# A change to a kernel

A Trainium2 kernel in raw Bass. Each change is traced through the code before it is run; then its result is given, and at the end why.

## The inputs

From the reference program:

~~~python
D_MODEL = 1024
BATCH = 1
SEQ = 512
DEPTH = 2
DA_HEADS = 4
DA_QK_DIM = 64
DA_V_DIM = 2 * DA_QK_DIM
DA_QK_WIDTH = DA_HEADS * 2 * DA_QK_DIM
DA_WIDTH = DA_HEADS * DA_V_DIM
ROPE_THETA = 500000.0
ROT_DIM = DA_QK_DIM // 4
Q_BLOCK = 128
HG_HEADS = 4
HG_K_DIM = 128
HG_V_DIM = 128
HG_K_WIDTH = HG_HEADS * HG_K_DIM
HG_V_WIDTH = HG_HEADS * HG_V_DIM
HG_CHUNK = 64
FFN_HIDDEN = -(-8 * D_MODEL // (3 * 256)) * 256
NORM_EPS = 1e-6
IN_SIZES = (DA_QK_WIDTH, DA_QK_WIDTH, DA_WIDTH,
            HG_K_WIDTH, HG_K_WIDTH, HG_K_WIDTH, HG_V_WIDTH, HG_V_WIDTH,
            D_MODEL, D_MODEL)
IN_WIDTH = sum(IN_SIZES)
D_MIX = D_MODEL
HEAD_DIM = 64
D_SC = D_MIX // 4
D_ATT = D_MIX // 2
D_CC = D_MIX // 4
N_Q_HEADS = D_ATT // HEAD_DIM
N_KV_HEADS = 2
GQA_GROUP = N_Q_HEADS // N_KV_HEADS
SC_WIDTH = 3
CC_WIDTH = 31
WINDOW = 128
BLOCK = 128
ROPE_THETA_2 = 10000.0
D_FF = 2816
LN_EPS = 1e-5
ALPHA = (2.0 * DEPTH) ** 0.25
BETA = (8.0 * DEPTH) ** -0.25
def setup_inputs(seed=0):
    out = dict(first_inputs(seed))
    for name, value in second_inputs(seed + 1).items():
        if name != "x":
            out[name + "_2"] = value
    return out
def setup_inputs(seed=0):
    import zlib
    import numpy as np
    out = dict(_drawn_inputs(seed))
    spreads = {}
    factors = {'da_norm': 4.342,
     'hg_norm': 6.102,
     'ffn_norm': 2.739,
     'attn_sink_2': 8.0,
     'cc_conv_b_2': 8.0,
     'cc_ln_g_2': 8.0,
     'cc_ln_b_2': 8.0}
    for name, (base, spread) in spreads.items():
        noise = np.random.default_rng([zlib.crc32(name.encode()), seed]).standard_normal(out[name].shape)
        drawn = base * np.exp(spread * noise) if base else spread * noise
        out[name] = __import__('jax').numpy.asarray(drawn.astype(out[name].dtype))
    for name, factor in factors.items():
        out[name] = (out[name] * factor).astype(out[name].dtype)
    return out
~~~

## The kernel

This version passes the check below. Parts that the changes do not touch are left out, as marked.

~~~python
import math
from contextlib import ExitStack
import numpy as np
import concourse.bass as bass
from concourse import mybir
FP = mybir.dt.float32
FR = mybir.dt.float32r
BF = mybir.dt.bfloat16
U8 = mybir.dt.uint8
I32 = mybir.dt.int32
ALU = mybir.AluOpType
ACT = mybir.ActivationFunctionType
AX = mybir.AxisListType
# ... lines 14 to 25 stand in the diff
BIG = 1e30
PCOL = {}
_n = 0
for _name, _k in (("attn_norm", 16), ("ffn_norm", 16), ("final_norm", 8), ("da_norm", 8), ("hg_norm", 8),
                  ("lb", 16), ("ln1", 32), ("ln2", 32), ("ln3", 32), ("sc_w", 12), ("cc_w", 124), ("cc_b", 4), ("cc_g", 4), ("cc_lb", 4),
# ... lines 31 to 54 left out
class Queue:
    def __init__(self, sem, lat=60.0):
        self.sem = sem
# ... lines 58 to 61 left out
    def do(self, fn, *after, sig=True, cost=70.0):
        waits = {}
        for s, v in flat(after):
            self.clock = max(self.clock, s.t[v])
            if self.seen.get(s, 0) < v:
                self.seen[s] = v
                waits[s] = v
        self.clock += cost
        self.ops.append((list(waits.items()), fn, self.sem if sig else None, 1))
        if sig:
            self.sem.n += 1
            self.sem.t[self.sem.n] = self.clock + self.lat
            return (self.sem, self.sem.n)
        return None
    def dma(self, out, in_, sem, *after):
        n = 1
        for d in out.shape:
            n *= d
        self.do(lambda e: e.dma_start(out, in_), *after, sig=False, cost=n * 4 / 350.0)
        w, fn, _, _ = self.ops[-1]
        self.ops[-1] = (w, fn, sem, 16)
        sem.n += 16
        sem.t[sem.n] = self.clock + 2000.0
        return (sem, sem.n)
    def last(self):
        return (self.sem, self.sem.n)
    def emit(self, e):
        for waits, fn, sem, inc in self.ops:
# ... lines 90 to 92 left out
            if sem is not None:
                ins.then_inc(sem.h, inc)
class Buf:
    def __init__(self, ap, free=None):
        self.ap = ap
        self.free = free if free is not None else []
class Ring:
    def __init__(self, bufs):
        self.all = list(bufs)
        self.q = list(bufs)
    def pop(self):
        b = min(self.q, key=lambda b: when(b.free))
        self.q.remove(b)
        return b
    def get(self):
        while not self.q:
            yield None
        return self.pop()
    def get2(self):
        while len(self.q) < 2:
            yield None
        return self.pop(), self.pop()
    def put(self, buf, *toks):
        buf.free = list(toks)
        self.q.append(buf)
    def renew(self, toks):
        assert len(self.q) == len(self.all), "a buffer is still out"
        for b in self.q:
            b.free = list(toks)
# ... lines 122 to 124 left out
        self.th = [None] * len(hi)
        self.tl = [None] * len(lo)
# ... lines 127 to 134 left out
def build_program(nc, a, stop=None):
    ctx = ExitStack()
    with ctx:
        P = Prog()
        nsem = [0]
        def sem():
            nsem[0] += 1
            return Sem(ctx.enter_context(nc.semaphore(f"s{nsem[0]}")))
        PE, AC, DV, PO = Queue(sem(), 200.0), Queue(sem()), Queue(sem()), Queue(sem())
        SP = Queue(sem())
        base = BASE
        names = [0]
        def at(off, cols, dt=FP, name=None):
            names[0] += 1
            t = nc.alloc_sbuf_tensor_at(f"{name or 'm'}_{names[0]}", [128, cols], dt, offset=base + off)
            return t
        KB = 1024
        off = [0]
        def take(nbytes):
            o = off[0]
            off[0] += (nbytes + 31) // 32 * 32
            assert off[0] <= LIMIT - base, (off[0], LIMIT - base)
            return o
        def here(cols, dt=FP, size=4, name=None):
            return at(take(cols * size), cols, dt, name)
# ... lines 160 to 166 stand in the diff
        nsink = here(16, name="nsink")
        M_off = take(8 * 1024)
        R = here(512, name="R")
        msk = here(7 * 128, U8, 1, name="msk")
        lbt = here(40, name="lbt")
# ... lines 172 to 182 stand in the diff
        wlo = [here(1024, FR, name="wlo") for _ in range(NR)]
        X_off = take(16 * KB)
        X = [at(X_off + 2 * KB * k, 512, name="X") for k in range(8)]
        Hh = [here(512, FR, name="Hh") for _ in range(8)]
        Hl = [here(512, FR, name="Hl") for _ in range(8)]
# ... lines 188 to 190 left out
        def big(kb, cols, dt=FP, size=4, name=None):
            o = int(kb * KB)
            assert o + cols * size <= BIGSZ, (name, kb, BIGSZ / KB)
            return at(B0 + o, cols, dt, name)
        ps = [ctx.enter_context(nc.psum_tensor(f"ps{i}", [128, 512], FP)) for i in range(8)]
        banks = Ring([Buf(ps[i]) for i in range(8)])
        def bank():
            while len(banks.q) < NS.reserve:
                yield None
            b = banks.pop()
            if when(b.free) > PE.clock:
                yield b.free
            return b
        def fence():
            return [PE.last(), AC.last(), DV.last(), PO.last()]
# ... lines 206 to 213 left out
        def act(out, in_, func, *after, bias=0.0, scale=1.0, accum=None):
            want = ACT_SET.get(func)
            n = cols_of(out)
            cost = 0.834 * n + (52 if in_psum(in_) else 93) + (93 if accum is not None else 0)
            if not isinstance(bias, float) or not isinstance(scale, float):
                cost += 93
            if want is not None and cur_set[0] != want:
                cur_set[0] = want
                AC.do(lambda e: e.preload_act_table_set(want), sig=False, cost=1283)
            if accum is None:
                return AC.do(lambda e: e.activation(out, in_, func, bias=bias, scale=scale), *after, cost=cost)
            return AC.do(lambda e: e.activation(out, in_, func, bias=bias, scale=scale, accum_out=accum), *after,
                         cost=cost)
        def tt(out, x, y, op, *after, q=None):
            n = cols_of(out)
            return (q or DV).do(lambda e: e.tensor_tensor(out, x, y, op), *after,
                                cost=68 + n * (2.26 if q is PO else 1.042))
        def ts(out, x, s1, s2, o1, o2, *after, q=None):
            n = cols_of(out)
            cost = 68 + n * (1.18 if q is PO else 1.042 if in_psum(x) else 0.521)
            if s2 is None:
                return (q or DV).do(lambda e: e.tensor_scalar(out, x, s1, None, o1), *after, cost=cost)
            return (q or DV).do(lambda e: e.tensor_scalar(out, x, s1, s2, o1, o2), *after, cost=cost)
        def stt(out, x, s, y, o1, o2, *after):
            n = cols_of(out)
            return DV.do(lambda e: e.scalar_tensor_tensor(out=out, in0=x, scalar=s, in1=y, op0=o1, op1=o2), *after,
                         cost=68 + 1.16 * n)
        def copy(out, x, *after):
            return DV.do(lambda e: e.tensor_copy(out, x), *after,
                         cost=68 + cols_of(out) * (1.042 if in_psum(x) else 0.521))
# ... lines 244 to 248 left out
        def mm(out, l, r, start, stop, *after, sig=False):
            n = cols_of(out)
            if l.dtype == FP:
                cost = max(4 * 0.4167 * n + 4, 213)
            elif l.dtype == FR:
                cost = 0.4167 * n + 3 if n >= 256 else 216
            else:
                cost = 0.4167 * n + 3
            return PE.do(lambda e: e.matmul(out, l, r, start=start, stop=stop), *after, sig=sig, cost=cost)
        def tr(out, x, *after, sig=False):
            return PE.do(lambda e: e.transpose(out, x, ident), *after, sig=sig, cost=110)
# ... lines 260 to 266 left out
        NS = State()
        NS.R_ready = False
        NS.ready = False
        NS.reserve = 3
        chunks = []
        s_raw = [sem() for _ in range(NR)]
# ... lines 273 to 294 left out
        first, side = [], []
# ... lines 296 to 312 left out
        def spawn(g, lst=None):
            lst = side if lst is None else lst
            lst.append([g, None])
            return lst[-1]
        def advance():
# ... lines 318 to 326 left out
            _, _, lst, ent = min(ents, key=lambda v: v[:2])
# ... lines 328 to 333 left out
        NS.stuck = 0
        NS.evacs = 0
        NS.evaced = 0
        jobs = []
        def job(chs, nb, evac, before=None):
# ... lines 339 to 351 left out
        def run_jobs():
            for ids, segs, nb, evac, before in jobs:
# ... lines 354 to 356 left out
                for c, sg in zip(ids, segs):
# ... lines 358 to 360 left out
                    for i, (k, A, kt, b, st, sp) in enumerate(sg):
# ... lines 362 to 374 left out
                        mm(out, wh, A.hi[kt], st, False, hi_tok[c], A.th[kt], free)
                        mm(out, wh, A.lo[kt], False, False, A.tl[kt])
                        done[c] = mm(out, wl, A.hi[kt], False, sp, lo_tok[c], sig=True)
                        A.rd[kt] = done[c]
                        A.nrd[kt] += 1
# ... lines 380 to 387 stand in the diff
        t_c = SP.dma(prm[:, :], a["prm"], s_c)
        t_c = SP.dma(cst[:, :], a["cst"], s_c)
        def early_loads():
            load(0)
            for k in range(8):
                SP.dma(X[k][:, :], a["xT"][:, 512 * k:512 * k + 512], s_x[k])
# ... lines 394 to 399 stand in the diff
            NS.t_q = SP.dma(wst[:, :], a["wmask"], s_p)
            NS.t_q = SP.dma(mst[:, :], a["msk"], s_p)
        def col(name, i, n=1):
            return prm[:, PCOL[name] + i:PCOL[name] + i + n]
# ... lines 404 to 410 stand in the diff
            t = tt(w0, lbraw[:, :, 0, :], lbraw[:, :, 1, :], ALU.max, t_c)
            t0 = tt(w1, lbraw[:, :, 0, :], w0, ALU.subtract, t)
            t1 = tt(w2, lbraw[:, :, 1, :], w0, ALU.subtract, t0)
# ... lines 414 to 446 left out
        def tables():
# ... lines 448 to 469 left out
            for rnd in range(2):
# ... lines 471 to 475 left out
                if rnd == 0:
                    t = stt(ang[:, :], n1[:, :], -d3, ang[:, :], ALU.mult, ALU.add, t)
            t = ts(ang[:, :], ang[:, :], 3.1415925, -3.1415925, ALU.min, ALU.max, t)
            t1 = act(S_t[:, :], ang[:, :], ACT.Sin, t, scale=col("rsgn", 0))
            t2 = act(m1[:, :], ang[:, :], ACT.Sin, t, scale=0.5)
            t2 = act(m1[:, :], m1[:, :], ACT.Square, t2)
            yield [t2]
# ... lines 483 to 503 stand in the diff
                t = mm(b.ap[:, j:j + 1], sq[:, 128 * j:128 * j + 128], ones[:, 0:1], True, True, t_sq, t_c,
                       b.free, sig=(j == 3))
            s = yield from st_ring.get()
            yield [t]
            t = ts(s.ap[:, 0:4], b.ap[:, 0:4], scale, eps, ALU.mult, ALU.add, t, s.free)
            banks.put(b, t)
            t = PO.do(lambda e: e.tensor_tensor(s.ap[:, 4:8], s.ap[:, 0:4], pm05[:, 0:4], ALU.pow), t, t_pm, cost=960)
# ... lines 511 to 517 stand in the diff
        pm05 = nlam[:, 4:8]
        t_pm = PO.do(lambda e: e.memset(pm05, -0.5))
        slot = []
        for s in range(2):
# ... lines 522 to 525 left out
            sl.q, sl.V, sl.bg = [big(20 * s + 14 + 2 * i, 512) for i in range(3)]
            slot.append(sl)
        AT_r = Ring([Buf(big(76, 2048)), Buf(at(M_off, 2048))])
# ... lines 529 to 535 stand in the diff
        gateR = [big(o, 512, FR) for o in g_off]
        oH = Acts([at(X_off + 2 * KB * h, 512, FR) for h in range(4)],
                  [at(X_off + 8 * KB + 2 * KB * h, 512, FR) for h in range(4)])
        oD = Acts([big(o, 512, FR) for o in (42, 20, 34, 36)], [big(76 + 2 * h, 512, FR) for h in range(4)])
        daQ = [big(2 * i, 512, FR) for i in range(2)]
        daK = [big(o, 512, FR) for o in (4, 6, 108)]
# ... lines 542 to 547 left out
        FT = Ring([Buf(big(o, 512)) for o in (88, 90, 98, 100, 102, 104, 106)])
        H = Acts([t[:, :] for t in Hh], [t[:, :] for t in Hl])
        HP = Acts(H.hi, H.lo)
# ... lines 551 to 556 left out
        def prep_x(k, gname, gi, tok, hfree, sfree):
            def g():
# ... lines 559 to 569 left out
                H.tl[k] = stt(H.lo[k], X[k][:, :], col(gname, gi), H.hi[k].bitcast(FP), ALU.mult, ALU.subtract,
                              th, hfree)
                H.th[k] = th
            H.th[k] = H.tl[k] = None
            if k == 7:
                NS.R_ready = False
# ... lines 576 to 582 stand in the diff
        class Head:
            pass
        def hg_gate(st, l, h, d, bk, tok):
# ... lines 586 to 634 left out
        def hg_main(st, l, h, prev):
# ... lines 636 to 694 left out
            tq = [tt(Q[:, 640 - 512 * d:1152 - 512 * d], q[:, :], E[:, 512 * d:512 * d + 512], ALU.mult, st.eg, st.q)
# ... lines 696 to 758 left out
            st.last_g = fence()
        def norm_out(b, t, gcol, extra, st, O, h, ofree):
            nb = yield from NB.get()
            yield [t]
            to = act(nb_o[:, :], b.ap[:, :], ACT.Copy, t, nb.free)
# ... lines 764 to 770 stand in the diff
                while st.bg is None:
                    yield None
                t = tt(nb_r[:, :], nb_r[:, :], extra[:, :], ALU.mult, t, st.bg)
            yield [t]
            th = act(O.hi[h], nb_r[:, :], ACT.Copy, t, ofree())
# ... lines 776 to 834 left out
        def da_block(st, l, qt):
            sm = yield from st_ring.get()
            mx, ng, su, r_ = (sm.ap[:, 2 * i:2 * i + 2] for i in range(4))
# ... lines 838 to 907 left out
        s_re = [sem() for _ in range(8)]
        s_sp = sem()
        scr = a["scr"]
        xtok = [(s_x[k], 16) for k in range(8)]
        def w1(name, l, n):
            return a[name][l, n]
        def in_job(l, n, evac, before=None):
            job([(a["win1"][l, n], 1024, [(k, H, k, 0, k == 0, k == 7) for k in range(8)])], 1, evac, before)
        def first_block(l):
# ... lines 917 to 1054 left out
            for n in range(8):
                def ev(b, t, n=n):
                    def g():
                        x_ = yield from TMP.get()
                        y_ = yield from TMP.get()
# ... lines 1060 to 1091 left out
        def up_job(w, j, fix, ev, bef=None):
            A = HP if fix and j < NFIX else H
            if fix and j in (POOL_MX if fix[0] == 'ln1' else POOL_LO):
                on_pool.add(len(chunks))
            job([(w, 1024, [(k, A, k, 0, k == 0, k == 7) for k in range(8)])], 1, ev, bef)
        def ffn(gu, dn, acc, useR, before=None, fix=None):
            for n in range(22):
                s_ = {}
# ... lines 1100 to 1107 stand in the diff
                        if useR:
                            t1 = tt(x_.ap[:, :], b[0].ap[:, :], R[:, :], ALU.mult, t, NS.tR, x_.free)
                            banks.put(b[0], t1)
                            yield [t1]
                            s["t"] = act(x_.ap[:, :], x_.ap[:, :], ACT.Silu, t1)
                        else:
                            s["t"] = act(x_.ap[:, :], b[0].ap[:, :], ACT.Silu, t, x_.free)
                            banks.put(b[0], s["t"])
                        s["g"] = x_
                    spawn(g())
                def ev_U(b, t, s=s_, n=n):
# ... lines 1119 to 1132 stand in the diff
                            t1 = tt(y_.ap[:, :], y_.ap[:, :], x_.ap[:, :], ALU.mult, t1, s["t"])
                        else:
                            t1 = tt(y_.ap[:, :], b[0].ap[:, :], x_.ap[:, :], ALU.mult, t, s["t"], y_.free)
                            banks.put(b[0], t1)
                        FT.put(x_, t1)
# ... lines 1138 to 1165 left out
        def ffn_a(l):
            def acc(n, b, t):
                xtok[n] = tt(X[n][:, :], X[n][:, :], b.ap[:, :], ALU.add, t, xtok[n])
                banks.put(b, xtok[n])
                if l == 0:
                    prep_x(n, "attn_norm", 8 * (l + 1) + n, xtok[n], NS.hfree, NS.sfree)
                    NS.spill.append(SP.dma(scr[:, 512 * n:512 * n + 512], X[n][:, :], s_sp, xtok[n]))
                else:
# ... lines 1174 to 1182 stand in the diff
            H.reset()
            HP.reset()
            NS.sfree = fence()
# ... lines 1186 to 1212 stand in the diff
                    LN.s1 = PO.do(lambda e: e.tensor_copy(L_s1[:, :], X[0][:, :]), t, NS.sfree, cost=1830)
# ... lines 1214 to 1225 stand in the diff
            spawn(g(), first)
            if n == 7:
                spawn(ln_finish(name, l, 4.0 * EPS_LN if name != "ln2" else EPS_LN, final), first)
        def ln_finish(name, l, eps, final):
# ... lines 1230 to 1276 stand in the diff
            yield [HP.rd[k], xtok[k]]
            th = act(H.hi[k], X[k][:, :], ACT.Copy, xtok[k], HP.rd[k])
# ... lines 1279 to 1288 stand in the diff
            i = NORMS.index(norm)
            base = 4 * NFIX * (i % 3)
            f = [FX.f]
# ... lines 1292 to 1298 stand in the diff
                    t = SP.dma(z.ap[:, :], a["wfix"][i, j, :, 512 * hf:512 * hf + 512], s_fx[k], z.free)
                    yield [t, tg]
                    b = yield from bank()
# ... lines 1302 to 1312 left out
            v = fxt[:, base:base + 4 * NFIX].rearrange("p (j h c) -> p j h c", h=2, c=2)
            fx_tok[norm] = tt(v[:, :, 0, :], v[:, :, 0, :], v[:, :, 1, :], ALU.add, t1)
        def fixed(norm, j, b, t, ring, two=None):
            i = NORMS.index(norm)
# ... lines 1317 to 1334 stand in the diff
            begins = which == 1 and l == 0
            def acc(n, b, t):
                ln_acc(n, b, t, 2.0 * ALPHA, nm, l, stop == f"b{l}{nm}" or (which == 2 and l == 1))
# ... lines 1338 to 1360 left out
        q2 = [[big(32 + 4 * i + 2 * j, 512, FR) for j in range(2)] for i in range(4)]
        k2 = [big(o, 512, FR) for o in (48, 50, 103)]
        v2 = [big(52 + 2 * j, 512) for j in range(2)]
        e2 = Ring([Buf(big(56 + 1.5 * i, 384)) for i in range(4)])
        w2 = Ring([Buf(big(62 + 1.5 * i, 384)) for i in range(4)])
        p2 = Ring([Buf((big(68 + 3 * i, 384), big(69.5 + 3 * i, 384))) for i in range(2)])
        up = [big(74 + 2.25 * i, 542) for i in range(4)]
        cacc = [big(83 + 2 * i, 512) for i in range(2)]
# ... lines 1369 to 1375 stand in the diff
        def mixer_b(l):
            M = State()
            def before():
                f = fence()
# ... lines 1380 to 1382 left out
                tz = []
# ... lines 1384 to 1388 left out
                if l == 0:
                    SP.dma(C2[:, :], a["tab2"][:, 0:512], s_tb, f)
                    NS.ttab = SP.dma(S2[:, :], a["tab2"][:, 512:1024], s_tb, f)
            def rope2(b, tok, f, dst, out, j=NFIX):
                if j < NFIX:
                    while H.tl[7] is None:
# ... lines 1395 to 1401 stand in the diff
                t2 = swap(w.ap[:, :], x_[:, :], 16, t, w.free)
                t3 = tt(z.ap[:, :], x_[:, :], C2[:, :], ALU.mult, t, t2, NS.ttab, z.free)
                if j >= NFIX:
# ... lines 1405 to 1411 left out
                TM2.put(z, tl)
                out[:] = tl
            def ev_k(b, t):
                M.k = []
# ... lines 1416 to 1422 stand in the diff
                    TM2.put(z, t2)
                    yield [t2]
                    hv = lambda x_, i: x_[:, :].rearrange("p (j h c) -> p j h c", j=4, h=2)[:, :, i, :]
                    t0 = act(hv(v2[0], 0), hv(s_.ap, 0), ACT.Copy, t2, M.tz)
                    t1 = act(hv(v2[1], 1), hv(s_.ap, 1), ACT.Copy, t2, M.tz)
# ... lines 1428 to 1431 left out
            def unit(p, qt):
# ... lines 1433 to 1435 left out
                mx, ng, su, r_ = (sm.ap[:, 2 * i:2 * i + 2] for i in range(4))
# ... lines 1437 to 1450 left out
                for c, (b, t) in enumerate(bs):
                    yield [t]
                    tm = reduce_max(mx[:, c:c + 1], b.ap[:, 0:nk], t, sm.free)
# ... lines 1454 to 1477 left out
                for c in range(2):
                    yield [ws[c][1]]
                    b = yield from bank()
                    for j in range(k1 - k0):
                        s_ = slice(128 * j, 128 * j + 128)
# ... lines 1483 to 1491 left out
                for c in range(2):
                    for j in range(k1 - k0):
                        t = mm(b.ap[:, 0:128], v2[c][:, 128 * (k0 + j):128 * (k0 + j) + 128],
                               pt.ap[c][:, 128 * j:128 * j + 128], n_ == 0, n_ == 2 * (k1 - k0) - 1, tp, M.v, b.free,
                               sig=(n_ == 2 * (k1 - k0) - 1))
# ... lines 1497 to 1523 left out
            def ev_q(b, t, p):
                spawn(rope2(b[0], t, split_q, q2[p], M.q[p], 2 if p == 0 else NFIX))
                if p == 0:
                    MX.reset()
                    spawn(units())
# ... lines 1529 to 1536 stand in the diff
                        banks.put(b[0], t1)
                    M.sg[i] = (z, t1)
                spawn(g())
            def ev_a(b, t, i):
                def g():
                    while M.sg[i] is None:
# ... lines 1543 to 1550 stand in the diff
                        banks.put(b[0], t1)
                    TM2.put(z, t1)
                    yield from conv(i, t1)
# ... lines 1554 to 1581 left out
            def cc_norm():
# ... lines 1583 to 1595 left out
                z = yield from TM2.get()
                t0 = act(c_sq[:, :], cacc[0][:, :], ACT.Square, td[0], M.f)
                t1 = act(z.ap[:, :], cacc[1][:, :], ACT.Square, td[1], z.free)
                yield [t1]
# ... lines 1600 to 1606 stand in the diff
                yield td
                for i in range(2):
                    td[i] = act(cacc[i][:, :], cacc[i][:, :], ACT.Silu, td[i], scale=col("cc_g", 2 * l + i),
                                bias=col("cc_lb", 2 * l + i))
# ... lines 1611 to 1623 left out
            def ev_h(b, t, i):
                def g():
                    while M.sc[i] is None:
                        yield None
                    z, tz = M.sc[i]
# ... lines 1629 to 1638 left out
            def ev_b(b, t, i):
                def g():
                    while M.sd[i] is None:
                        yield None
                    z, tz = M.sd[i]
# ... lines 1644 to 1689 left out
        s_o = sem()
# ... lines 1691 to 1694 left out
        def _(e):
# ... lines 1696 to 1698 left out
        def _(e):
            AC.emit(e)
        @block.vector
        def _(e):
            DV.emit(e)
        @block.gpsimd
        def _(e):
            PO.emit(e)
        @block.tensor
        def _(e):
# ... lines 1709 to 1713 left out
def host(inputs):
# ... lines 1715 to 1725 left out
    sg = np.ones((128, 1), np.float32)
    for c in range(2):
        sg[64 * c:64 * c + 8, 0] = -1.0
# ... lines 1729 to 1734 stand in the diff
    for n in (128, 64, 32, 16, 8, 4, 2):
        ms.append((j // n == t // n) & ((j % n < n // 2) != (t % n < n // 2)))
    msk = np.concatenate(ms, axis=1).astype(np.float32)
    c8 = lambda w: np.ascontiguousarray(w.reshape(2, 8, 128, -1, 128).transpose(0, 3, 2, 1, 4)).reshape(2, -1, 128, 1024)
# ... lines 1739 to 1755 left out
    wm = np.concatenate([np.where(t < j, -1e30, 0.0), np.where(t > j, -1e30, 0.0), np.zeros((128, 128))],
                        axis=1).astype(np.float32)
# ... lines 1758 to 1765 left out
    first = [10, 11, 6, 14, 12, 15, 13][:NFIX]
# ... lines 1767 to 1770 left out
    gbr = np.stack([np.concatenate([f(n + "_g_2")[l], f(n + "_b_2")[l]]) for n, l in
                    (("ln1", 0), ("ln2", 0), ("ln3", 0), ("ln1", 1), ("ln2", 1))])
    x = f("x")[0]
    arr = {
        "wfix": np.ascontiguousarray(wfix), "gb": np.ascontiguousarray(gbr),
        "xT": np.ascontiguousarray(x.T.reshape(8, 128, 512).transpose(1, 0, 2)).reshape(128, 4096),
# ... lines 1777 to 1783 stand in the diff
        "sink": np.ascontiguousarray(f("attn_sink_2").reshape(1, 16)), "wmask": wm, "tab2": tab2,
        "wgu2": wgu1, "wd2": dn(f("ffn1_w_down_2")),
        "wgu3": wgu2, "wd3": dn(f("ffn2_w_down_2")),
# ... lines 1787 to 1801 left out
~~~

## The check

Each version is built for the chip and then run in the instruction-level simulator with its race detector on. The run must end, and the outputs must be finite and agree with the reference within bounds. A version can fail by a data race, a semaphore race, a deadlock, NaN or inf, wrong values, a read of memory that it has not written, or a refusal by the build. The simulator fills memory that was never written with NaN and refuses most reads of bytes that still belong to an earlier tile.

## Change 1, to the kernel above

~~~diff
--- before.py
+++ after.py
@@ -14,12 +14,14 @@
 T = 512
 NFIX = 4
 DEPTH = 2
-HOLD = 2
+HOLD = 3
+LN_PRE = ()
+LN_ADD = (6, 7)
 NPO = 20
 LN_DV = ((6, 7), (7,))
 LN_DV2 = ((1, 2, 3, 4, 5, 7), (7,))
 POOL_LO = (0, 1, 2, 3, 4)
-POOL_MX = range(0, 16, 2)
+POOL_MX = range(2, 12, 2)
 EPS_RMS = 1e-6
 EPS_LN = 1e-5
 ALPHA = (2.0 * DEPTH) ** 0.25
@@ -160,7 +162,6 @@
         prm = here(NPRM, name="prm")
         cst = here(256, name="cst")
         ident, ones = cst[:, 0:128], cst[:, 128:256]
-        onesr = here(128, FR, name="onesr")
         identb = here(128, BF, 2, name="identb")
         wmask = here(256, BF, 2, name="wmask")
         sink = here(16, name="sink")
@@ -172,11 +173,11 @@
         nlam = here(8, name="nlam")
         small = here(64, name="small")
         fxt = here(12 * NFIX, name="fxt")
-        here4 = [(here(4, FR)[:, :], here(4, FR)[:, :]) for _ in range(2)]
+        here8 = [here(8, FR) for _ in range(2)]
+        rows = here(128, FR, name="rows")
         tabs = [here(512, name=f"tab{i}") for i in range(4)]
         C_t, S_t, RC, RS = tabs
-        D2_off = take(2048)
-        D2 = at(D2_off, 512, FR, "D2")
+        selr = here(512, FR, name="selr")
         NR = 3
         raw = [here(1024, name="raw") for _ in range(NR)]
         whi = [here(1024, FR, name="whi") for _ in range(NR)]
@@ -380,8 +381,10 @@
                 tok = done[ids[-1]]
                 spawn(evac_gen(evac, bks, tok, NS.evacs), first)
                 NS.evacs += 1
+        s_sl = sem()
         s_c, s_x, s_p, s_q = sem(), [sem() for _ in range(8)], sem(), sem()
         mst = big(20, 896, name="mst")
+        selst = big(106, 512, name="selst")
         posi = big(8, 512, I32, name="posi")
         lamv = big(10, 512, name="lamv")
         wst = big(18, 384, name="wst")
@@ -394,6 +397,7 @@
                 if k == 3:
                     load(1)
             load(2)
+            NS.t_sl = SP.dma(selst[0:8, :], a["sel"], s_sl)
             NS.t_q = SP.dma(posi[:, :], a["pos"].broadcast_to([128, 512]), s_p)
             NS.t_q = SP.dma(lamv[:, :], a["lam"].broadcast_to([128, 512]), s_p)
             NS.t_q = SP.dma(sink[:, :], a["sink"].broadcast_to([128, 16]), s_p)
@@ -404,7 +408,8 @@
         def setup():
             yield [t_c]
             NS.t_wm = [act(identb[:, :], ident, ACT.Copy, t_c)]
-            NS.t_or = act(onesr[:, :], ones, ACT.Copy, t_c)
+            yield [NS.t_sl]
+            NS.t_sel = act(selr[0:8, :], selst[0:8, :], ACT.Copy, NS.t_sl)
             lbraw = prm[:, PCOL["lb"]:PCOL["lb"] + 16].rearrange("p (d l h) -> p d l h", d=2, l=2)
             sc8 = lambda i: lbt[:, 8 * i:8 * i + 8].rearrange("p (d h) -> p d h", d=2)
             w0, w1, w2 = [sc8(i) for i in range(3)]
@@ -483,21 +488,24 @@
             t = ts(C_t[:, :], m1[:, :], -2.0, 1.0, ALU.mult, ALU.add, t2)
             NS.t_tab = [t1, t]
         st_ring = Ring([Buf(small[:, 8 * i:8 * i + 8]) for i in range(1, 7)])
-        rr_ring = Ring([Buf(here4[i]) for i in range(2)])
-        def spread(r, rr, D, b, t, Dfree):
-            th = act(rr.ap[0], r, ACT.Copy, t, rr.free)
-            tl = tt(rr.ap[1], r, rr.ap[0].bitcast(FP), ALU.subtract, t, th, rr.free)
-            ds = []
-            for i in range(2):
-                d = tt(D[i].rearrange("p (j c) -> p j c", j=4), ident[:, None, :].broadcast_to([128, 4, 128]),
-                       rr.ap[i].bitcast(FP)[:, :, None].broadcast_to([128, 4, 128]), ALU.mult, th, tl, t_c, Dfree)
-                ds.append(d)
-            rr_ring.put(rr, d)
-            yield ds
-            for i in range(2):
-                t = mm(b.ap[:, :], onesr[:, :], D[i], i == 0, i == 1, ds, NS.t_or, b.free, sig=(i == 1))
-            return t
-        def rstd(sq, t_sq, scale, eps, D, Dfree, out):
+        rr_ring = Ring([Buf(here8[i]) for i in range(2)])
+        def spread(r, rr, b, t):
+            th = copy(rr.ap[:, 0:4], r, t, rr.free)
+            tl = tt(rr.ap[:, 4:8], r, rr.ap[:, 0:4].bitcast(FP), ALU.subtract, t, th, rr.free)
+            yield [tl]
+            rw = yield from row_ring.get()
+            t = tr(b.ap[0:8, 0:128], rr.ap[:, :].bitcast(FP), th, tl, b.free, t_c, sig=True)
+            rr_ring.put(rr, t)
+            yield [t]
+            t = act(rw.ap, b.ap[0:8, 0:128], ACT.Copy, t, rw.free)
+            yield [t]
+            for j in range(4):
+                c_ = slice(128 * j, 128 * j + 128)
+                t1 = mm(b.ap[:, c_], selr[0:8, c_], rw.ap, True, True, t, NS.t_sel, sig=(j == 3))
+            row_ring.put(rw, t1)
+            return t1
+        row_ring = Ring([Buf(rows[0:8, :])])
+        def rstd(sq, t_sq, scale, eps, out):
             yield [t_sq]
             b = yield from bank()
             for j in range(4):
@@ -511,7 +519,7 @@
             yield [t]
             rr = yield from rr_ring.get()
             b = yield from bank()
-            t = yield from spread(s.ap[:, 4:8], rr, D, b, t, Dfree)
+            t = yield from spread(s.ap[:, 4:8], rr, b, t)
             st_ring.put(s, t)
             out["bank"], out["tok"] = b, t
             yield [t]
@@ -529,7 +537,6 @@
         KQ = Ring([Buf((big(60 + 4 * i, 512), big(62 + 4 * i, 512))) for i in range(4)])
         TMP = Ring([Buf(big(84 + 2 * i, 512)) for i in range(4)])
         nb_o, nb_sq, nb_r = [big(92 + 2 * i, 512) for i in (0, 1, 3)]
-        nb_D = [big(96, 512, FR)[:, :], D2[:, :]]
         NB = Ring([Buf(None)])
         g_off = [100, 102, 104, 106, 64, 66, 68, 70, 72, 74, 22, 24, 26, 28, 30, 32]
         gate = [big(o, 512) for o in g_off]
@@ -576,7 +583,7 @@
             spawn(g(), first)
         def make_R(scale, eps):
             o = {}
-            yield from rstd(nb_o, NS.t, scale, eps, nb_D, fence(), o)
+            yield from rstd(nb_o, NS.t, scale, eps, o)
             NS.tR = act(R[:, :], o["bank"].ap[:, :], ACT.Copy, o["tok"], fence())
             banks.put(o["bank"], NS.tR)
             NS.R_ready = True
@@ -764,7 +771,7 @@
             banks.put(b, to)
             tq = act(nb_sq[:, :], nb_o[:, :], ACT.Square, to)
             o = {}
-            yield from rstd(nb_sq, tq, 1.0 / 128.0, EPS_RMS, nb_D, nb.free, o)
+            yield from rstd(nb_sq, tq, 1.0 / 128.0, EPS_RMS, o)
             t = stt(nb_r[:, :], nb_o[:, :], gcol, o["bank"].ap[:, :], ALU.mult, ALU.mult, o["tok"], NS.t_lam)
             banks.put(o["bank"], t)
             if extra is not None:
@@ -1100,8 +1107,9 @@
                 def ev_G(b, t, s=s_, n=n):
                     def g():
                         if fix and 2 * n < NFIX:
-                            x_, t1 = yield from fixed(fix, 2 * n, b[0], t, FT)
-                            s["t"] = act(x_.ap[:, :], x_.ap[:, :], ACT.Silu, t1)
+                            x_, t1, wb = yield from fixed(fix, 2 * n, b[0], t, FT)
+                            yield [t1]
+                            s["t"] = act(x_.ap[:, :], x_.ap[:, :], ACT.Silu, t1, bias=wb)
                             s["g"] = x_
                             return
                         x_ = yield from FT.get()
@@ -1119,14 +1127,14 @@
                     def g():
                         isfix = fix and 2 * n + 1 < NFIX
                         if isfix:
-                            y_, t1 = yield from fixed(fix, 2 * n + 1, b[0], t, FT)
+                            y_, t1, wb = yield from fixed(fix, 2 * n + 1, b[0], t, FT)
                         else:
                             y_ = yield from FT.get()
                         while "g" not in s:
                             yield None
                         x_ = s["g"]
                         if isfix:
-                            t1 = tt(y_.ap[:, :], y_.ap[:, :], x_.ap[:, :], ALU.mult, t1, s["t"])
+                            t1 = stt(y_.ap[:, :], y_.ap[:, :], wb, x_.ap[:, :], ALU.add, ALU.mult, t1, s["t"])
                         elif useR:
                             t1 = tt(y_.ap[:, :], b[0].ap[:, :], R[:, :], ALU.mult, t, NS.tR, y_.free)
                             banks.put(b[0], t1)
@@ -1174,9 +1182,7 @@
                     prep_x(n, "final_norm", n, xtok[n], NS.hfree, NS.sfree)
             ffn(lambda n, u: a["wgu1"][l, 2 * n + u], lambda n: a["wd1"][l, n], acc, True)
         L_m0, L_s1, L_s2, L_sq = [at(M_off + 2048 * i, 512) for i in range(4)]
-        L_r = [at(M_off + 2048 * i, 512, FR)[:, :] for i in range(4)]
-        L_DR, L_DC = [L_r[0], L_r[3]], [L_r[1], L_r[2]]
-        L_C = RC
+        L_M = RC
         LN = State()
         def ln_start():
             NS.hfree = PE.last()
@@ -1186,27 +1192,43 @@
             LN.m0 = LN.s1 = LN.s2 = None
             LN.n = 0
         def ln_acc(n, b, t, scale, name, l, final):
-            t = stt(X[n][:, :], X[n][:, :], scale, b.ap[:, :], ALU.mult, ALU.add, t, xtok[n])
-            banks.put(b, t)
-            xtok[n] = t
             if n == 7:
                 NS.R_ready = False
+            if n == 0:
+                t = stt(X[0][:, :], X[0][:, :], scale, b.ap[:, :], ALU.mult, ALU.add, t, xtok[0])
+                banks.put(b, t)
+                LN.pre = [None] * 8
+            def early():
+                for k in range(1, 8):
+                    xtok[k] = tt(X[k][:, :], X[k][:, :], L_m0[:, :], ALU.subtract, xtok[k], LN.m0,
+                                 q=PO if k in LN_PRE else DV)
+                    LN.pre[k] = xtok[k]
+                    yield [xtok[k]]
             def g(t=t):
                 if n == 0:
                     yield [t]
                     s_ = yield from bank()
                     t1 = mm(s_.ap[:, :], ones, X[0][:, :], True, True, t, s_.free, sig=True)
                     yield [t1]
-                    LN.m0 = act(L_m0[:, :], s_.ap[:, :], ACT.Copy, t1, NS.sfree, scale=1.0 / 128.0)
+                    LN.m0 = act(L_m0[:, :], s_.ap[:, :], ACT.Copy, t1, NS.sfree, scale=1.0 / (128.0 * scale))
                     banks.put(s_, LN.m0)
+                    yield [LN.m0]
+                    spawn(early(), first)
+                    t = stt(X[0][:, :], L_m0[:, :], -scale, X[0][:, :], ALU.mult, ALU.add, t, LN.m0)
+                else:
+                    while LN.pre[n] is None:
+                        yield None
+                    yield [LN.pre[n]]
+                    t = stt(X[n][:, :], X[n][:, :], scale, b.ap[:, :], ALU.mult, ALU.add, t, LN.pre[n])
+                    banks.put(b, t)
+                xtok[n] = t
                 while LN.n != n:
                     yield None
-                yield [LN.m0]
-                t = tt(X[n][:, :], X[n][:, :], L_m0[:, :], ALU.subtract, t, LN.m0)
-                xtok[n] = t
                 yield [t]
                 on_dv = LN_DV2 if name == "ln2" else LN_DV
                 q1, q2 = (DV if n in on_dv[i] else PO for i in range(2))
+                if n and n == 7:
+                    t1 = act(L_sq[:, :], X[n][:, :], ACT.Square, t, LN.s2, NS.sfree)
                 if not final:
                     th = act(H.hi[n], X[n][:, :], ACT.Copy, t, NS.hfree, scale=col(name, 16 * l + 2 * n))
                 if n == 0:
@@ -1214,12 +1236,16 @@
                     LN.s2 = act(L_s2[:, :], X[0][:, :], ACT.Square, t, NS.sfree)
                 else:
                     LN.s1 = tt(L_s1[:, :], L_s1[:, :], X[n][:, :], ALU.add, t, LN.s1, q=q1)
-                    t1 = act(L_sq[:, :], X[n][:, :], ACT.Square, t, LN.s2, NS.sfree)
+                    if n < 7:
+                        t1 = act(L_sq[:, :], X[n][:, :], ACT.Square, t, LN.s2, NS.sfree)
+                if n == 7:
+                    yield [t1]
+                    LN.s2 = tt(L_s2[:, :], L_s2[:, :], L_sq[:, :], ALU.add, t1, LN.s2, q=q2)
                 if not final:
                     HP.tl[n] = stt(H.lo[n], X[n][:, :], col(name, 16 * l + 2 * n), H.hi[n].bitcast(FP),
                                    ALU.mult, ALU.subtract, th, NS.hfree)
                     HP.th[n] = th
-                if n:
+                if 0 < n < 7:
                     yield [t1]
                     LN.s2 = tt(L_s2[:, :], L_s2[:, :], L_sq[:, :], ALU.add, t1, LN.s2, q=q2)
                 LN.n += 1
@@ -1230,47 +1256,66 @@
             while LN.n != 8:
                 yield None
             yield [LN.s1, LN.s2]
-            b = yield from bank()
+            bm = yield from bank()
+            br = yield from bank()
+            tst = []
             for i, (S_, ts_) in enumerate(((L_s1, LN.s1), (L_s2, LN.s2))):
+                b = (bm, br)[i]
                 for j in range(4):
-                    t = mm(b.ap[:, 4 * i + j:4 * i + j + 1], S_[:, 128 * j:128 * j + 128], ones[:, 0:1], True, True,
-                           ts_, b.free, sig=(i == 1 and j == 3))
+                    t = mm(b.ap[:, j:j + 1], S_[:, 128 * j:128 * j + 128], ones[:, 0:1], True, True,
+                           ts_, b.free, sig=(j == 3))
+                tst.append(t)
             sa = yield from st_ring.get()
             sb_ = yield from st_ring.get()
+            yield [tst[0]]
+            md, v, r_, q_ = sa.ap[:, 0:4], sa.ap[:, 4:8], sb_.ap[:, 0:4], sb_.ap[:, 4:8]
+            tm = ts(md, bm.ap[:, 0:4], -1.0 / 1024.0, None, ALU.mult, None, tst[0], sa.free)
+            t1 = tt(q_, md, md, ALU.mult, tm, sb_.free)
+            t2 = ts(v, br.ap[:, 0:4], 1.0 / 1024.0, eps, ALU.mult, ALU.add, tst[1], sa.free)
+            bm.free, br.free = [tm], [t2]
+            t2 = tt(v, v, q_, ALU.subtract, t1, t2)
+            t = PO.do(lambda e: e.tensor_tensor(r_, v, pm05[:, 0:4], ALU.pow), t2, t_pm, sb_.free, cost=960)
+            rr = yield from rr_ring.get()
+            tM = yield from spread(md, rr, bm, tm)
+            yield [tM]
+            LN.tM = (copy(L_M[:, :], bm.ap[:, :], tM, NS.sfree) if final else
+                     act(L_M[:, :], bm.ap[:, :], ACT.Copy, tM, NS.sfree))
+            banks.put(bm, LN.tM)
+            xr = [LN.s1, LN.s2]
+            def add_mean():
+                for k in range(8):
+                    yield [LN.tM]
+                    xtok[k] = tt(X[k][:, :], X[k][:, :], L_M[:, :], ALU.add, LN.tM, xtok[k], xr, HP.tl[k], HP.th[k],
+                                 q=PO if k in LN_ADD else DV)
+                    LN.am[k] = xtok[k]
+            LN.am = [None] * 8
+            spawn(add_mean(), first)
             yield [t]
-            md, v, r_, c_ = sa.ap[:, 0:4], sa.ap[:, 4:8], sb_.ap[:, 0:4], sb_.ap[:, 4:8]
-            t1 = ts(md, b.ap[:, 0:4], 1.0 / 1024.0, None, ALU.mult, None, t, sa.free)
-            t2 = ts(v, b.ap[:, 4:8], 1.0 / 1024.0, eps, ALU.mult, ALU.add, t)
-            banks.put(b, t2)
-            t1 = tt(c_, md, md, ALU.mult, t1, sb_.free)
-            t2 = tt(v, v, c_, ALU.subtract, t1, t2)
-            t = PO.do(lambda e: e.tensor_tensor(r_, v, pm05[:, 0:4], ALU.pow), t2, t_pm, cost=960)
-            yield [t]
-            tc = stt(c_, md, -1.0, r_, ALU.mult, ALU.mult, t)
-            f = [NS.sfree, LN.s1, LN.s2, t]
             rr = yield from rr_ring.get()
-            br = yield from bank()
-            tR = yield from spread(r_, rr, L_DR, br, t, f)
-            rr = yield from rr_ring.get()
-            bc = yield from bank()
+            tR = yield from spread(r_, rr, br, t)
+            st_ring.put(sa, tR)
+            st_ring.put(sb_, tR)
+            yield [tR]
             NS.tR = act(R[:, :], br.ap[:, :], ACT.Copy, tR, NS.sfree)
             banks.put(br, NS.tR)
-            tC = yield from spread(c_, rr, L_DC, bc, tc, f)
-            st_ring.put(sa, tC)
-            st_ring.put(sb_, tC)
-            yield [tC]
-            LN.tC = act(L_C[:, :], bc.ap[:, :], ACT.Copy, tC, NS.sfree)
-            banks.put(bc, LN.tC)
             NS.R_ready = True
-            yield [LN.tC]
+            yield [NS.tR]
             for k in range(8):
+                while LN.am[k] is None:
+                    yield None
                 gcol, bcol = col(name, 16 * l + 2 * k), col(name, 16 * l + 2 * k + 1)
-                t = tt(X[k][:, :], X[k][:, :], R[:, :], ALU.mult, NS.tR, xtok[k], LN.s1, LN.s2, HP.tl[k], HP.th[k])
-                t = tt(X[k][:, :], X[k][:, :], L_C[:, :], ALU.add, t, LN.tC, q=PO if k % 2 else DV)
-                yield [t]
-                xtok[k] = act(X[k][:, :], X[k][:, :], ACT.Identity, t, scale=gcol, bias=bcol)
                 if not final:
+                    t = tt(X[k][:, :], X[k][:, :], R[:, :], ALU.mult, NS.tR, xtok[k])
+                    yield [t]
+                    xtok[k] = act(X[k][:, :], X[k][:, :], ACT.Identity, t, scale=gcol, bias=bcol)
                     spawn(true_h(k), first)
+                    continue
+                t = tt(X[k][:, :], X[k][:, :], R[:, :], ALU.mult, NS.tR, xtok[k], q=PO if k in (2, 5, 7) else DV)
+                if k in (1, 4):
+                    xtok[k] = ts(X[k][:, :], X[k][:, :], gcol, bcol, ALU.mult, ALU.add, t)
+                else:
+                    yield [t]
+                    xtok[k] = act(X[k][:, :], X[k][:, :], ACT.Identity, t, scale=gcol, bias=bcol)
         def true_h(k):
             while HP.nrd[k] < NFIX:
                 yield None
@@ -1279,10 +1324,10 @@
             yield [th]
             H.tl[k] = tt(H.lo[k], X[k][:, :], H.hi[k].bitcast(FP), ALU.subtract, th, HP.rd[k])
             H.th[k] = th
-        FX = Ring([Buf(big(96, 512)), Buf(big(108, 512)), Buf(at(D2_off, 512))])
+        FX = Ring([Buf(big(96, 512)), Buf(big(108, 512))])
         FXG = [big(92, 512), big(94, 512)]
         NORMS = [("ln1", 0), ("ln2", 0), ("ln3", 0), ("ln1", 1), ("ln2", 1)]
-        s_fx = [sem() for _ in range(4)]
+        s_fx = [sem() for _ in range(3)]
         fx_tok = {}
         fx_read = [[] for _ in range(3)]
         def weight_sums(norm):
@@ -1292,7 +1337,7 @@
             for hf in range(2):
                 for p in range(2):
                     tg = SP.dma(FXG[p][:, :], a["gb"][i, 1024 * p + 512 * hf:1024 * p + 512 * hf + 512]
-                                .unsqueeze(0).broadcast_to([128, 512]), s_fx[3], f)
+                                .unsqueeze(0).broadcast_to([128, 512]), s_fx[2], f)
                 for j in range(NFIX):
                     z = yield from FX.get()
                     k = FX.all.index(z)
@@ -1317,18 +1362,12 @@
             c = 4 * NFIX * (i % 3) + 4 * j
             while H.tl[7] is None:
                 yield None
-            z, u = two if two else (yield from ring.get2())
-            t1 = tt(z.ap[:, :], b.ap[:, :], R[:, :], ALU.mult, t, NS.tR, z.free)
+            z = two if two else (yield from ring.get())
+            t1 = stt(z.ap[:, :], L_M[:, :], fxt[:, c:c + 1], b.ap[:, :], ALU.mult, ALU.add, t, LN.tM, fx_tok[norm], z.free)
             banks.put(b, t1)
-            t2 = act(u.ap[:, :], L_C[:, :], ACT.Identity, LN.tC, fx_tok[norm], u.free,
-                     scale=fxt[:, c:c + 1], bias=fxt[:, c + 1:c + 2])
-            yield [t2]
-            fx_read[i % 3] = fx_read[i % 3][-NFIX + 1:] + [t2]
-            t1 = tt(z.ap[:, :], z.ap[:, :], u.ap[:, :], ALU.add, t1, t2)
-            if not two:
-                ring.put(u, t1)
-            yield [t1]
-            return z, t1
+            fx_read[i % 3] = fx_read[i % 3][-NFIX + 1:] + [t1]
+            t1 = tt(z.ap[:, :], z.ap[:, :], R[:, :], ALU.mult, t1, NS.tR)
+            return z, t1, fxt[:, c + 1:c + 2]
         def ffn_b(l, which):
             gu, dn = a[f"wgu{which + 1}"], a[f"wd{which + 1}"]
             nm = "ln1" if which == 1 else "ln3"
@@ -1369,7 +1408,7 @@
         cpo = [big(87 + 2 * i, 512) for i in range(2)]
         cpr = Ring([Buf(big(91 + 2 * i, 512)) for i in range(2)])
         TM2 = Ring([Buf(big(o, 512)) for o in (95, 97, 99, 101, 105, 107)])
-        c_sq, c_D, c_mu = L_s1, [L_r[0], L_r[3]], L_s2
+        c_sq, c_mu = L_s1, L_s2
         CN = Ring([Buf(RS)])
         C2, S2 = C_t, S_t
         s_tb = sem()
@@ -1395,7 +1434,8 @@
                         yield None
                 z, w = yield from TM2.get2()
                 if j < NFIX:
-                    _, t = yield from fixed(("ln1", l), j, b, tok, TM2, (z, w))
+                    _, t, wb = yield from fixed(("ln1", l), j, b, tok, TM2, z)
+                    t = ts(z.ap[:, :], z.ap[:, :], wb, None, ALU.add, None, t)
                     x_ = z.ap
                 else:
                     x_, t = b.ap, tok
@@ -1416,7 +1456,10 @@
                 spawn(rope2(b[0], t, split_k, k2, M.k, 0))
             def ev_v(b, t):
                 def g():
-                    z, t1 = yield from fixed(("ln1", l), 1, b[0], t, TM2)
+                    z, t1, wb = yield from fixed(("ln1", l), 1, b[0], t, TM2)
+                    yield [t1]
+                    t1 = act(z.ap[:, :], z.ap[:, :], ACT.Identity, t1, bias=wb)
+                    yield [t1]
                     s_ = yield from bank()
                     for j in range(4):
                         t2 = tr(s_.ap[:, 128 * j:128 * j + 128], z.ap[:, 128 * j:128 * j + 128], t1, s_.free, sig=(j == 3))
@@ -1529,8 +1572,9 @@
             def ev_sig(b, t, i):
                 def g():
                     if 3 + 2 * i < NFIX:
-                        z, t1 = yield from fixed(("ln1", l), 3 + 2 * i, b[0], t, TM2)
-                        t1 = act(z.ap[:, :], z.ap[:, :], ACT.Sigmoid, t1)
+                        z, t1, wb = yield from fixed(("ln1", l), 3 + 2 * i, b[0], t, TM2)
+                        yield [t1]
+                        t1 = act(z.ap[:, :], z.ap[:, :], ACT.Sigmoid, t1, bias=wb)
                     else:
                         z = yield from TM2.get()
                         t1 = act(z.ap[:, :], b[0].ap[:, :], ACT.Sigmoid, t, z.free)
@@ -1543,8 +1587,8 @@
                         yield None
                     z, tz = M.sg[i]
                     if 4 + 2 * i < NFIX:
-                        y, t1 = yield from fixed(("ln1", l), 4 + 2 * i, b[0], t, TM2)
-                        t1 = tt(up[i][:, 15:527], y.ap[:, :], z.ap[:, :], ALU.mult, t1, tz, M.tz)
+                        y, t1, wb = yield from fixed(("ln1", l), 4 + 2 * i, b[0], t, TM2)
+                        t1 = stt(up[i][:, 15:527], y.ap[:, :], wb, z.ap[:, :], ALU.add, ALU.mult, t1, tz, M.tz)
                         TM2.put(y, t1)
                     else:
                         t1 = tt(up[i][:, 15:527], b[0].ap[:, :], z.ap[:, :], ALU.mult, t, tz, M.tz)
@@ -1600,7 +1644,7 @@
                 tq = tt(c_sq[:, :], c_sq[:, :], z.ap[:, :], ALU.add, t0, t1)
                 TM2.put(z, tq)
                 o = {}
-                yield from rstd(c_sq, tq, 1.0 / 256.0, EPS_LN, c_D, M.f, o)
+                yield from rstd(c_sq, tq, 1.0 / 256.0, EPS_LN, o)
                 for i in range(2):
                     td[i] = tt(cacc[i][:, :], cacc[i][:, :], o["bank"].ap[:, :], ALU.mult, o["tok"], td[i])
                 banks.put(o["bank"], td[1])
@@ -1729,6 +1773,7 @@
     prm = np.concatenate(cols + [iv, sg], axis=1)
     assert prm.shape[1] == NPRM, (prm.shape, NPRM)
     cst = np.concatenate([np.eye(128, dtype=np.float32), np.ones((128, 128), np.float32)], axis=1)
+    sel = np.repeat(np.tile(np.eye(4, dtype=np.float32), (2, 1)), 128, axis=1)
     j = np.arange(128)[:, None]
     t = np.arange(128)[None, :]
     ms = []
@@ -1777,7 +1822,7 @@
         "pos": np.ascontiguousarray(f("positions")).astype(np.int32, copy=False),
         "prm": np.ascontiguousarray(prm),
         "lam": np.ascontiguousarray(f("da_lambda").reshape(1, 512)),
-        "cst": np.ascontiguousarray(cst), "msk": np.ascontiguousarray(msk),
+        "cst": np.ascontiguousarray(cst), "sel": sel, "msk": np.ascontiguousarray(msk),
         "win1": c8(f("w_in")),
         "wab": np.ascontiguousarray(np.concatenate([c4(f("w_a")), c4(f("w_b"))], axis=3)).reshape(2, 8, 128, 1024),
         "wo": c8(f("w_o")), "wgu1": gu(f("w_gate"), f("w_up")), "wd1": dn(f("w_down")),
~~~

### Trace

1. Hunks in order.
- Constants: `HOLD` 3, `LN_PRE`, `LN_ADD`, `POOL_MX`: scheduling and engine choice.
- `onesr` and `D2` removed; `here8` (2×8 FR), `rows` (128 FR), `selr` (512 FR) added.
- `s_sl`, `selst = big(106, 512)`, DMA of `a["sel"]` into `selst[0:8]`; `setup` copies it to `selr[0:8]`.
- `spread` rewritten: hi/lo columns, PE transpose into `b[0:8, 0:128]`, ACT copy to `rows`, four selector matmuls.
- `rstd` callers lose `D`, `Dfree`.
- `ffn`, `rope2`, `ev_v`, `ev_sig`, `ev_a`: `fixed` returns a bias `wb`, added by the caller.
- `ln_acc`: `early()` subtracts `L_m0` before accumulation; bank release moves into `g`.
- `ln_finish`: banks `bm`, `br`; `L_M = RC`; `add_mean`.
- `FX` has 2 buffers, `s_fx` 3 semaphores.
- Host: `sel`.

2. Does `a["sel"]` exist? `arr` gains `"sel"`, shape tile(eye(4),(2,1)) = 8×4, repeated to 8×512, matching `selst[0:8, :]`. The lines that declare the DRAM inputs are left out.

3. Space. Removed: 512 + 2048 + 4×32 = 2688 bytes. Added: 2×32 + 512 + 2048 = 2624. The total shrinks by 64 bytes. Semaphores: +1 `s_sl`, −1 `s_fx`.

4. `selst` at 106–108 KB overlaps `gate` offset 106, `FT` and `TM2` (105, 107). Is the read ordered before those writes? `act(selr..., NS.t_sl)` waits for `s_sl` ≥ 16, a semaphore with a single DMA. `FX` sits at 96 and 108 and ends or starts clear of it. The later writers come deep in the first block or after it, after PE results that depend on ACT instructions issued after this copy; most of their fences are in left-out lines. `selr` is written before its first read, since every selector matmul lists `NS.t_sel`.

5. `spread`, values. `rr[:, 0:4]` = hi, `rr[:, 4:8]` = r − hi. The transpose gives rows 0–3 hi, 4–7 lo, columns tokens within block. For j = 0: `selr[0:8, 0:128]` has ones in rows 0 and 4, so out[m, n] = hi0[n] + lo0[n] in columns 0–127. For j = 3: rows 3 and 7, columns 384–511. Shapes are K = 8, M = 128, N = 128. Each matmul has start and stop set and nothing accumulates; the Trainium skill (PSUM — Partial Sum Buffer) states that a first matmul clears bits over the bank, not data, so blocks 0–2 survive j = 3.

6. `spread`, ordering. `tr` waits `th, tl, b.free`. The ACT copy waits the transpose and `rw.free`. Matmul j = 0 overwrites the bank region the copy read, and waits on that copy's token `t`. `rr` is returned with the transpose token, `rw` with `t1`. With one `rows` buffer, the holder yields only on its own tokens and takes no other ring, so no cycle forms.

7. Legality. `tr(out, x)` passes the full 128×128 `ident`; the input is [128, 8], contraction over 128 partitions, output [8, 128] fp32 in PSUM from partition 0. The shapes agree. `copy` on DVE now writes the FR tile; DVE already writes FR outputs through `tt` and `stt`, and the Trainium skill does not say anything against `tensor_copy` doing so. Both selector operands are FR tiles written under their FR names. New Pool work is `tt` on `X` and `L_M`, both SBUF.

8. `ln_acc` arithmetic. Old: Y = scale·X + b − m0 with m0 = colsum(Y0)/128. New `L_m0` = m0/scale. n = 0: `stt(X0, L_m0, -scale, X0, mult, add)` = Y0 − m0. n ≥ 1: scale·(X − m0/scale) + b, the same value. Order on `X[k]`: `early` waits `xtok[k], LN.m0`; the `stt` waits `LN.pre[n]` and the bank token. `LN.pre` is reset at n = 0, before any `g` of this norm polls it.

9. Can held banks stall the build? `g` for n ≥ 1 holds its bank until `LN.pre[n]`, which needs `g` for n = 0 to obtain a bank; `bank()` needs 3 free. Bank 0 is returned at once in `ln_acc`, and `g(0)` is spawned first. Once it has its bank, all later steps need none. The limit that `HOLD` sets is in left-out lines.

10. Squares. n = 7: the square is issued first, waiting `LN.s2` of n = 6 (the last reader of `L_sq`), as `LN.n == 7` guarantees; `t1` is then added under `if n == 7`. n = 1..6 keep the old path; n = 0 writes `L_s2` directly. Each tile is counted once.

11. `ln_finish`. `md` = −mean, `q_` = md², v = s2/1024 + eps − md². `bm.free, br.free = [tm], [t2]` capture the PSUM readers before `t2` is rebound, so each transpose waits for them. `ts` on `br` waits `tst[1]`. The Pool pow writes `r_` after `t2` and `sb_.free`. `sa` and `sb_` return with `tR`, which follows the pow, the DVE copy of `r_`, and on DVE the earlier copies of `md`. ACT and DVE readers sit on different banks.

12. `X` update: (X + L_M)·R·g + b equals the old X·R + C form. `add_mean` waits `LN.tM`, `xtok[k]`, `LN.s1`, `LN.s2`, `HP.tl[k]`, `HP.th[k]`; `s1` and `s2` chain through every earlier sum and square that reads `X[k]`, including the Pool adds, and `HP.tl[k]` and `HP.th[k]` cover the readers that write `H`. The R multiply waits `xtok[k]` once `LN.am[k]` is set. In the final norm `HP` was reset, and the old line passed the same tokens.

13. `L_M` and `R` overwrite. Both writes wait `NS.sfree`, the fence of `ln_start`, as `L_C` and `R` did. Readers of the previous norm: `fixed`, `add_mean` for k = 0 to 5 and the multiplies of `X` by `R` (all DVE), and `add_mean` on Pool for k = 6, 7. `fixed` and `true_h` complete before H is usable, and `H.tl[7]` follows `add_mean`, so these precede the next fence.

14. `fixed`: old z = b·R + c0·(−mean·r) + c1; new (L_M·c0 + b)·R, plus `wb` = c1. Equal. It starts after `H.tl[7]`, so `LN.tM` and `NS.tR` are current. Is the `wb` read covered before `fxt` is rewritten? `fx_read` records only the `stt` token. Slot i % 3 is rewritten three norms later. On DVE the `wb` reads are covered by the later fence that the DMAs in `weight_sums` wait for (`f = [FX.f]`), since the writer waits for those DMAs. On ACT the Silu and Sigmoid results feed DVE instructions, the Identity result feeds the PE transposes, and later fences cover all three, so DVE has already waited past those ACT tokens. Reads of `wb` follow `fx_tok` through `t1`.

15. Callers. `rope2` passes `z` as `two`, a `Buf` object and truthy; `w` stays for `swap`. With `NFIX` = 4, `4 + 2*i < NFIX` is never true. `FX.all.index` gives 0 or 1, and `s_fx[2]` serves `FXG`, with no clash. Removed `Dfree` waits guarded only the removed D tiles.

16. Weighing. No certain fault appears. Remaining risks are scheduler stalls from held banks, the early `selst` overlap, and builder rules on the [128, 8] transpose. The riskiest new access is the selector matmul overwriting the bank the ACT copy read, closed by `t` in `mm(b.ap[:, c_], selr[0:8, c_], rw.ap, True, True, t, NS.t_sel, ...)`. The version is expected to pass.

Verdict before the run: it passes the check (chance of passing: 66 in 100).

### Result

The version passed the check.

## Why change 1 passed

A near version failed with a data race:

~~~text
PsumBankConflict: PSUM bank conflict (core 0): DVE READ(ps3) and the earlier PE WRITE(ps3) both use PSUM bank 3, partitions 0-31, and nothing orders them: the earlier instruction is PE instruction #8811 and engine DVE is only synchronized with PE instructions through #8807.
Prior Instruction I-23724 :  PE Matmult out=[dt.float32@ps3_set+7:[[512, 128], [1, 1]]] in=[dt.float32@cst_2_50_set+128:[[256, 128], [1, 1]], dt.float32@m_204_252_set+384:[[512, 128], [1, 128]]] start_tensor_calc=True stop_tensor_calc=True tile_size=(128, 128) tile_position=(0, 0)  update:S[s1]++1
[cut]
~~~

From that version to this one (the hunks that bear on the fault; 4 others are left out):

~~~diff
--- before.py
+++ after.py
@@ -1257,9 +1257,11 @@
                 yield None
             yield [LN.s1, LN.s2]
-            b = yield from bank()
+            bm = yield from bank()
+            br = yield from bank()
             tst = []
             for i, (S_, ts_) in enumerate(((L_s1, LN.s1), (L_s2, LN.s2))):
+                b = (bm, br)[i]
                 for j in range(4):
-                    t = mm(b.ap[:, 4 * i + j:4 * i + j + 1], S_[:, 128 * j:128 * j + 128], ones[:, 0:1], True, True,
+                    t = mm(b.ap[:, j:j + 1], S_[:, 128 * j:128 * j + 128], ones[:, 0:1], True, True,
                            ts_, b.free, sig=(j == 3))
                 tst.append(t)
@@ -1268,15 +1270,15 @@
             yield [tst[0]]
             md, v, r_, q_ = sa.ap[:, 0:4], sa.ap[:, 4:8], sb_.ap[:, 0:4], sb_.ap[:, 4:8]
-            tm = ts(md, b.ap[:, 0:4], -1.0 / 1024.0, None, ALU.mult, None, tst[0], sa.free)
+            tm = ts(md, bm.ap[:, 0:4], -1.0 / 1024.0, None, ALU.mult, None, tst[0], sa.free)
             t1 = tt(q_, md, md, ALU.mult, tm, sb_.free)
-            t2 = ts(v, b.ap[:, 4:8], 1.0 / 1024.0, eps, ALU.mult, ALU.add, tst[1], sa.free)
-            banks.put(b, t2)
+            t2 = ts(v, br.ap[:, 0:4], 1.0 / 1024.0, eps, ALU.mult, ALU.add, tst[1], sa.free)
+            bm.free, br.free = [tm], [t2]
             t2 = tt(v, v, q_, ALU.subtract, t1, t2)
             t = PO.do(lambda e: e.tensor_tensor(r_, v, pm05[:, 0:4], ALU.pow), t2, t_pm, sb_.free, cost=960)
             rr = yield from rr_ring.get()
-            bm = yield from bank()
             tM = yield from spread(md, rr, bm, tm)
             yield [tM]
-            LN.tM = act(L_M[:, :], bm.ap[:, :], ACT.Copy, tM, NS.sfree)
+            LN.tM = (copy(L_M[:, :], bm.ap[:, :], tM, NS.sfree) if final else
+                     act(L_M[:, :], bm.ap[:, :], ACT.Copy, tM, NS.sfree))
             banks.put(bm, LN.tM)
             xr = [LN.s1, LN.s2]
~~~

The weakest place is the first PSUM read in `ln_finish`, which now starts after four of the eight statistic matmuls: `tm = ts(md, bm.ap[:, 0:4], ..., tst[0], sa.free)`. The Trainium skill (PSUM — Partial Sum Buffer) decides the case: two engines on one bank and quadrant at once collide even on disjoint columns, so the guard goes by bank. The message states the same rule.

The near version kept both sums in one bank, `b.ap[:, 4 * i + j:4 * i + j + 1]`. The write named in the message is at `ps3_set+7` with operand offset `+384`: column 4·1 + 3 and block 128·3, the last `L_s2` matmul, #8811. DVE was synchronized through #8807, four matmuls earlier, which matches `tst[0]`. The read is cut from the message; it is likely the `ts` of `b.ap[:, 0:4]`.

Here `b = (bm, br)[i]` sends the `L_s2` sums to `br`, so `tst[0]` covers every write into `bm`, and `br` is read after `tst[1]`. `bm.free, br.free = [tm], [t2]` holds the transposes of `spread` behind those reads. The kernel before the change shared one bank safely because `sig=(i == 1 and j == 3)` made both reads wait for all eight matmuls. The collision on a chip was not run.

The trace in hindsight. The pass was forecast without naming the deciding risk: step 11 checked `tst[1]` and the `free` tokens but never tied the `tst[0]` read to the bank split, and step 16 ranked another access riskiest. Step 11, "ACT and DVE readers sit on different banks", is false: DVE (`tm`, `t2`) and the ACT copy in `spread` both read `bm` and `br`, ordered by tokens. Step 13, "`fixed` and `true_h` complete before H is usable", is false for `fixed`, which starts only after `H.tl[7]` is set. Step 7's list of new Pool work is incomplete: in the final norm `q=PO if k in (2, 5, 7)` also puts multiplies of `X` by `R`, another SBUF tile, on Pool. Steps 2, 4, 9 and 14 rested on left-out lines. The run settles, in the simulator, the held banks, the `selst` overlap and the [128, 8] transpose.

To carry over. When a change lets a PSUM read wait on an earlier matmul's token, list every matmul into that same bank and quadrant that the token does not cover; disjoint columns do not separate them, a second bank or the last matmul's token does.
